# A change to a kernel

A Trainium2 kernel in raw Bass. Each change is traced through the code before it is run; then its result is given, and at the end why.

## The inputs

From the reference program:

~~~python
D_MODEL = 1024
BATCH = 1
SEQ = 512
DEPTH = 1
CONV_WIDTH = D_MODEL
CONV_K = 3
HEAD_DIM = 64
N_Q_HEADS = 8
N_KV_HEADS = 2
GQA_GROUP = N_Q_HEADS // N_KV_HEADS
WINDOW = 128
BLOCK = WINDOW
ROPE_THETA = 10000.0
Q_WIDTH = N_Q_HEADS * HEAD_DIM
KV_WIDTH = N_KV_HEADS * HEAD_DIM
D_FF = 2816
FFN_CONV_K = 3
EPS = 1e-5
IN_SIZES = (CONV_WIDTH, CONV_WIDTH, CONV_WIDTH, Q_WIDTH, KV_WIDTH, KV_WIDTH, D_MODEL, D_MODEL)
IN_WIDTH = sum(IN_SIZES)
IN_SPLITS = tuple(int(c) for c in np.cumsum(IN_SIZES)[:-1])
N_SB_HEADS = 8
N_FOX_HEADS = 8
SB_WIDTH = N_SB_HEADS * HEAD_DIM
FOX_WIDTH = N_FOX_HEADS * HEAD_DIM
MIX_WIDTH = SB_WIDTH + FOX_WIDTH
IN_WIDTH_2 = 3 * SB_WIDTH + 3 * FOX_WIDTH + N_FOX_HEADS
BLOCK_Q = 128
N_MOD = 9
EPS_2 = 1e-6
_drawn_inputs = setup_inputs
def setup_inputs(seed=0):
    out = dict(first_inputs(seed))
    for name, value in second_inputs(seed + 1).items():
        if name != "x":
            out[name + "_2"] = value
    return out
def setup_inputs(seed=0):
    import zlib
    import numpy as np
    out = dict(_drawn_inputs(seed))
    spreads = {}
    factors = {'b_attn_out': 4.341,
     'sinks': 5.548,
     'norm_ffn_w': 3.777,
     'ffn_conv_b': 5.4,
     'b_mod_2': 3.639,
     'g_ffn1_2': 6.342,
     'g_mix_2': 4.565,
     'g_q_2': 8.0,
     'g_k_2': 8.0,
     'g_ffn2_2': 7.942}
    for name, (base, spread) in spreads.items():
        noise = np.random.default_rng([zlib.crc32(name.encode()), seed]).standard_normal(out[name].shape)
        drawn = base * np.exp(spread * noise) if base else spread * noise
        out[name] = jnp.asarray(drawn.astype(out[name].dtype))
    for name, factor in factors.items():
        out[name] = (out[name] * factor).astype(out[name].dtype)
    return out
~~~

## The kernel

This version passes the check below. Parts that the changes do not touch are left out, as marked.

~~~python
from contextlib import ExitStack
import numpy as np
import concourse.bass as bass
from concourse import mybir
from concourse.alu_op_type import AluOpType as ALU
ACT = mybir.ActivationFunctionType
F32 = mybir.dt.float32
F32R = mybir.dt.float32r
I32 = mybir.dt.int32
AX_X = mybir.AxisListType.X
P = 128
SEQ = 512
TB = SEQ // P
D_MODEL = 1024
KC = D_MODEL // P
HEAD_DIM = 64
# ... lines 17 to 19 left out
N_SWA_HEADS = 8
IN1 = dict(cb=0, cc=1024, cx=2048, q=3072, k=3584, v=3712, gc=3840, ga=4864)
IN2 = dict(sq=0, sk=512, sv=1024, fq=1536, fk=2048, fv=2560, ff=3072)
N_FOX = 8
N_MOD = 9
# ... lines 25 to 28 left out
EPS1 = 1e-5
EPS2 = 1e-6
# ... lines 31 to 37 left out
SLOTS = 4
LN_EXP = "natural_log_exp_and_others"
# ... lines 40 to 44 left out
PACKED = ((0, 0, 512), (1, 512, 384), (2, 896, 384))
ATT_BANKS = ((2, 3, 4), (5, 6, 7))
N_STEPS = 8
N_SB = 4
HEAD_ORDER = (0, 1, 2, 3, 6, 4, 5, 7)
OPEN_STRIPS = 3
AUX = 7
# ... lines 52 to 61 stand in the diff
    _r = _t * P
    for _name, _n in _tile:
        VEC[_name] = _r
# ... lines 65 to 72 stand in the diff
    U[name] = len(UNITS)
    UNITS.extend(strips)
stage_units("qkv", [("w_in", IN1["q"] + c * P, 0, KC) for c in range(6)])
stage_units("conv", [("w_in", IN1[s] + t * P, 0, KC) for t in range(KC) for s in ("cc", "cx", "cb", "gc")])
# ... lines 77 to 87 left out
stage_units("gate_f", [("w_in_2", IN2["ff"] + N_FOX - P, 0, KC)])
stage_units("proj", [("w_in_2", IN2[s] + t * P, 0, KC) for names in (("sq", "sk", "sv"), ("fq", "fk", "fv")) for t in range(4) for s in names])
stage_units("w_o", [("w_o_2", t * P, 0, KC) for t in range(KC)])
# ... lines 91 to 97 stand in the diff
        Y_FILL[_f, _p] = 16 + _f * FF_TILES + sum(FF_PARTS[:_p])
def constants():
    c = np.zeros((P, N_CONST), np.float32)
    p, f = np.arange(P)[:, None], np.arange(P)[None, :]
    half = HEAD_DIM // 2
    c[:, C_IDENT:C_IDENT + P] = p == f
    c[:, C_ROT:C_ROT + P] = np.where(f % HEAD_DIM < half, -1.0 * (p == f + half), 1.0 * (p == f - half))
# ... lines 105 to 119 left out
def f32(t):
    return t.bitcast(F32)
def two_blocks(nc, d, out):
    ctx = ExitStack()
    with ctx:
        def sb(name, shape, dt=F32, stack=ctx):
            return stack.enter_context(nc.sbuf_tensor(name, shape, dt))
        def sem(name):
            return ctx.enter_context(nc.semaphore(name))
        w_hi = [sb(f"w_hi{n}", [P, KC, P], F32R) for n in range(SLOTS)]
        with ExitStack() as r0:
            w_raw = [sb(f"w_raw{n}", [P, KC, P], F32, r0) for n in range(SLOTS)]
        with ExitStack() as r0:
            w_lo = [sb(f"w_lo{n}", [P, KC, P], F32R, r0) for n in range(SLOTS)]
            ctx.push(r0.pop_all())
        x = sb("x", [P, KC, SEQ])
        vec = sb("vec", [P, 3 * P])
        consts = sb("consts", [P, N_CONST])
        ident = consts[:, C_IDENT:C_IDENT + P]
        ident_r = sb("ident_r", [P, P], F32R)
        ones = sb("ones", [P, P])
# ... lines 141 to 143 left out
        ones_neg = sb("ones_neg", [P, P], F32R)
        ones_r = sb("ones_r", [P, P], F32R)
        small = sb("small", [P, 40])
        sink_c = sb("sink_c", [P, N_SWA_HEADS])
        bf_c = sb("bf_c", [P, N_FOX])
        mod = sb("mod", [P, MOD_TILES])
        gains = sb("gains", [P, 6 * KC])
        c_act = sb("c_act", [P, KC])
        ssum = sb("ssum", [P, SEQ])
        rstd = sb("rstd", [P, SEQ])
        t_a = [sb(f"t_a{n}", [P, SEQ + 2]) for n in range(2)]
        t_b = [sb(f"t_b{n}", [P, SEQ]) for n in range(2)]
        sb("align", [P, 112])
        u_hi = sb("u_hi", [P, KC, SEQ], F32R)
        u_lo = sb("u_lo", [P, KC, SEQ], F32R)
        with ExitStack() as r1:
            heads = sb("heads", [P, 6, SEQ], F32, r1)
            fq, fk, nf = (sb(n, [P, SEQ], F32, r1) for n in ("fq", "fk", "nf"))
# ... lines 162 to 167 stand in the diff
        with ExitStack() as r2:
            x_in = sb("x_in", [P, TB, D_MODEL], F32, r2)
            vec_rows = sb("vec_rows", [P, 3, P], F32, r2)
        with ExitStack() as r2:
            mod_raw = [sb(f"mod_raw{n}", [P, D_MODEL], F32, r2) for n in range(MOD_RING)]
        with ExitStack() as r2:
# ... lines 174 to 188 left out
        with ExitStack() as r3:
            q_hi = sb("q_hi", [P, 2, SEQ], F32R, r3)
# ... lines 191 to 196 left out
            with ExitStack() as r4:
# ... lines 198 to 200 left out
            ctx.push(r3.pop_all())
        ps = ctx.enter_context(nc.psum_tensor("ps", [P, 8, SEQ], F32))
        att = (att_a, att_b)
# ... lines 204 to 212 stand in the diff
        squared, summed, total_done, rstd_set = (sem(n) for n in ("squared", "summed", "total_done", "rstd_set"))
        normed, u_hi_set, u_lo_set, x_updated = (sem(n) for n in ("normed", "u_hi_set", "u_lo_set", "x_updated"))
        hidden_set, y_hi_set, y_lo_set, hidden_act = (sem(n) for n in ("hidden_set", "y_hi_set", "y_lo_set", "hidden_act"))
        hidden_pre = sem("hidden_pre")
        rotated, roped, v_turned, v_set, k_copied, kv_set = (
            sem(n) for n in ("rotated", "roped", "v_turned", "v_set", "k_copied", "kv_set"))
        q_hi_set, q_lo_set, v_hi_set, v_lo_set = (sem(n) for n in ("q_hi_set", "q_lo_set", "v_hi_set", "v_lo_set"))
        w_scored, w_peak, w_exped, w_prob, w_turned, w_valued, w_out = (
            sem(n) for n in ("w_scored", "w_peak", "w_exped", "w_prob", "w_turned", "w_valued", "w_out"))
        p_hi_set, p_lo_set = sem("p_hi_set"), sem("p_lo_set")
        o_hi_set, o_lo_set, gated, g_set, ga_set, at_set = (
            sem(n) for n in ("o_hi_set", "o_lo_set", "gated", "g_set", "ga_set", "at_set"))
        mod_in = [sem(f"mod_in{n}") for n in range(MOD_RING)]
        mod_taken, mod_turned, mod_set = sem("mod_taken"), sem("mod_turned"), sem("mod_set")
        f_set, f_turned, f_sum, f_log, f_exp, fc_summed, fc_set, fc_turned, nf_set, aux_set = (
            sem(n) for n in ("f_set", "f_turned", "f_sum", "f_log", "f_exp", "fc_summed", "fc_set", "fc_turned", "nf_set", "aux_set"))
        proj_v, pv_turned = sem("proj_v"), sem("pv_turned")
# ... lines 230 to 237 left out
        def bank(b):
            return ps[:, b, :]
        def ubank(u):
            return ps[:, 3 if u == U["w_o"] + 2 else u % 2, :]
# ... lines 242 to 249 left out
        EPS_COL = {EPS1: small[:, 0:1], EPS2: small[:, 1:2]}
        v_t = t_a[0][:, 2:2 + SEQ]
        pos32 = t_a[0][:, 2:2 + SEQ]
        ang, rnd, cos_t, sin_t = att_a[:, 0:SEQ], att_a[:, SEQ:2 * SEQ], att_b[:, 0:SEQ], att_b[:, SEQ:2 * SEQ]
        w_mod = d["w_mod_2"][0]
        out_tok = out[0].rearrange("(t p) n -> p t n", p=P)
        GAIN = {"mix": lambda c: vcol("norm_mix_w", c), "ffn0": lambda c: vcol("norm_ffn_w", c)}
        SHIFT = {"mix": None, "ffn0": None}
        for _s, _name in enumerate(("ffn1", "mix2", "ffn2")):
# ... lines 259 to 277 stand in the diff
                    if m < MOD_RING:
                        e.wait_ge(hidden_set, KC)
                    else:
                        e.wait_ge(mod_taken, m - MOD_RING + 1)
                    e.dma_start(mod_raw[m % MOD_RING][:, :], w_mod[k * P:(k + 1) * P, s0:s0 + D_MODEL]).then_inc(mod_in[m % MOD_RING], 16)
        def scalar(e):
            own = [0]
            def after_own(ins):
                ins.then_inc(act_own, 1)
                own[0] += 1
                e.wait_ge(act_own, own[0])
            cut = [0]
            def cut_hi(u):
                if u >= N_UNITS or u < cut[0]:
                    return
                assert u == cut[0]
                cut[0] += 1
                n_k = UNITS[u][3]
                e.wait_ge(raw_in[u % SLOTS], 16 * (u // SLOTS + 1))
                e.activation(w_hi[u % SLOTS][:, 0:n_k, :], w_raw[u % SLOTS][:, 0:n_k, :], ACT.Copy).then_inc(hi_cut, 1)
            def squares(which, ready):
                n0 = SQ[which] * KC
                for c in range(KC):
                    ready(c)
                    if n0 + c >= 2:
                        e.wait_ge(summed, n0 + c - 1)
                    e.activation(t_b[c % 2][:, :], x[:, c, :], ACT.Square).then_inc(squared, 1)
            def root(which):
                e.preload_act_table_set(LN_EXP)
                e.wait_ge(total_done, SQ[which] + 1)
                after_own(e.activation(rstd[:, :], bank(AUX), ACT.Ln, bias=EPS_COL[EPS_OF[which]], scale=1.0 / D_MODEL))
                e.activation(rstd[:, :], rstd[:, :], ACT.Exp, scale=-0.5).then_inc(rstd_set, 1)
            def norm(which, first_unit):
                cut_hi(first_unit + 2)
                root(which)
# ... lines 313 to 319 stand in the diff
                                 bias=SHIFT[which](c) if SHIFT[which] else 0.0).then_inc(u_hi_set, 1)
            def residual(u0, which=None):
                for c in range(KC):
                    u = u0 + c
                    cut_hi(u + 2)
                    if which:
                        e.wait_ge(bank_read[u % 2], u // 2 + 1)
# ... lines 327 to 367 stand in the diff
                e.wait_ge(k_copied, 2)
                e.activation(k1[:, kv, :], bank(2 + kv), ACT.Copy).then_inc(kv_set, 1)
            def stage_heads(n, q_src, k_src, v_src):
                for h in range(2):
                    rows = slice(HEAD_DIM * h, HEAD_DIM * (h + 1))
                    e.activation(q_hi[rows, h, :], q_src[rows, :], ACT.Copy, scale=SCALE).then_inc(q_hi_set, 1)
                e.activation(k_hi[:, 0, :], k_src, ACT.Copy).then_inc(q_hi_set, 1)
                if v_src is not None:
                    stage_values(v_src)
            def stage_values(v_src):
                for h in range(2):
                    cols = slice(HEAD_DIM * h, HEAD_DIM * (h + 1))
                    e.activation(v_hi[:, :, h, cols], v_src(h), ACT.Copy).then_inc(v_hi_set, 1)
            def win_exp(n, head):
                nm, den, es = small[:, 8:12], small[:, 12:16], small[:, 16:20]
                e.wait_ge(w_peak, n + 1)
                for b in range(TB):
                    reg = ps[:, 2 + b // 2, (b % 2) * W_N:(b % 2 + 1) * W_N]
                    e.activation(att_a[:, b * W_N:(b + 1) * W_N], reg, ACT.Exp, bias=nm[:, b:b + 1], accum_out=den[:, b:b + 1])
                e.activation(es, nm, ACT.Exp, bias=sink_c[:, head:head + 1]).then_inc(w_exped, 1)
            def win_cut(n):
                e.wait_ge(w_turned, n + 1)
                for b, at, w in ((4, 0, 512), (5, 512, 384)):
                    e.activation(w_p_hi[:, at:at + w], ps[:, b, 0:w], ACT.Copy).then_inc(p_hi_set, 1)
            e.wait_ge(row_landed, 32)
            for r in range(4):
                for j in range(2):
                    t = 2 * r + j
                    for s, sec in enumerate(("cc", "cx", "cb", "gc")):
                        step = 4 * j + s
                        u = U["conv"] + 4 * t + s
# ... lines 399 to 409 left out
                        if step == 5:
                            e.wait_ge(w_valued, 2 * r + 2)
                            e.activation(q1[:, r, :], bank(O_BANK), ACT.Copy).then_inc(w_out, 1)
# ... lines 413 to 478 left out
            def stage_q(q_src, n0):
                for h in range(2):
                    rows = slice(HEAD_DIM * h, HEAD_DIM * (h + 1))
# ... lines 482 to 484 left out
            def stage_k_each(k_src):
                for h in range(2):
                    rows = slice(HEAD_DIM * h, HEAD_DIM * (h + 1))
# ... lines 488 to 512 left out
            def fox_exp(i, n):
# ... lines 514 to 516 left out
                for b in range(TB):
                    j = TB - 1 - b
                    ins = e.activation(att[n][:, TRI_OFF[j]:TRI_OFF[j] + TRI_N[j]], tri(slot_banks(i, n), j), ACT.Exp,
                                       bias=nm[:, b:b + 1], accum_out=den[:, b:b + 1])
# ... lines 521 to 648 left out
        def vector(e):
            own = [0]
            def after_own(ins):
                ins.then_inc(dve_own, 1)
                own[0] += 1
                e.wait_ge(dve_own, own[0])
            cut = [0]
            def cut_lo(u):
                if u >= N_UNITS or u < cut[0]:
                    return
                assert u == cut[0]
                cut[0] += 1
                n_k = UNITS[u][3]
                e.wait_ge(hi_cut, u + 1)
                e.tensor_tensor(w_lo[u % SLOTS][:, 0:n_k, :], w_raw[u % SLOTS][:, 0:n_k, :], f32(w_hi[u % SLOTS][:, 0:n_k, :]), ALU.subtract).then_inc(lo_cut, 1)
            def add_square(which, c):
                n = SQ[which] * KC + c
                e.wait_ge(squared, n + 1)
                if c == 0:
                    if SQ[which]:
                        e.wait_ge(total_done, SQ[which])
                    e.tensor_copy(ssum[:, :], t_b[0][:, :]).then_inc(summed, 1)
                else:
                    e.wait_ge(summed, n)
# ... lines 673 to 679 stand in the diff
                    if SHIFT[which] is None:
                        e.tensor_tensor(u_lo[:, c, :], t_b[c % 2][:, :], f32(u_hi[:, c, :]), ALU.subtract).then_inc(u_lo_set, 1)
                    else:
                        e.scalar_tensor_tensor(out=u_lo[:, c, :], in0=t_b[c % 2][:, :], scalar=SHIFT[which](c), in1=f32(u_hi[:, c, :]),
                                               op0=ALU.add, op1=ALU.subtract).then_inc(u_lo_set, 1)
                cut_lo(first_unit + 2)
                e.wait_ge(rstd_set, SQ[which] + 1)
                e.wait_ge(summed, SQ[which] * KC + KC)
                for c in range(KC):
                    if c >= 2:
                        low(c - 2)
                        e.wait_ge(u_lo_set, f * KC + c - 1)
                    e.scalar_tensor_tensor(out=t_b[c % 2][:, :], in0=x[:, c, :], scalar=GAIN[which](c), in1=rstd[:, :],
                                           op0=ALU.mult, op1=ALU.mult).then_inc(normed, 1)
                low(KC - 2)
                low(KC - 1)
# ... lines 696 to 708 left out
            def mod_chunk(m):
# ... lines 710 to 714 left out
                if k == 0:
                    e.tensor_scalar(acc, r, c_act[:, 0:1], None, ALU.mult).then_inc(mod_taken, 1)
                else:
                    e.wait_ge(mod_taken, m)
                    e.scalar_tensor_tensor(out=acc, in0=r, scalar=c_act[:, k:k + 1], in1=acc, op0=ALU.mult, op1=ALU.add).then_inc(mod_taken, 1)
            def conv(dst, src, w_col, last_sem, bias=None):
                if bias is None:
                    after_own(e.tensor_scalar(dst, src[:, 2:2 + SEQ], w_col(2), None, ALU.mult))
                else:
# ... lines 724 to 748 stand in the diff
            for table, turn, add in ((sin_t, 0.0, 0.0), (cos_t, 0.25, TWO_PI / 4)):
                after_own(e.tensor_scalar(rnd, ang, 1.0 / TWO_PI, turn, ALU.mult, ALU.add))
                after_own(e.tensor_scalar(rnd, rnd, ROUND, None, ALU.add))
                after_own(e.tensor_scalar(rnd, rnd, ROUND, None, ALU.subtract))
                after_own(e.scalar_tensor_tensor(out=table, in0=rnd, scalar=-PI_A, in1=ang, op0=ALU.mult, op1=ALU.add))
                after_own(e.scalar_tensor_tensor(out=table, in0=rnd, scalar=-PI_B, in1=table, op0=ALU.mult, op1=ALU.add))
                if add:
                    after_own(e.tensor_scalar(table, table, add, None, ALU.add))
                e.tensor_scalar(table, table, 3.141592, -3.141592, ALU.min, ALU.max).then_inc(angle_set, 1)
            def rope(c):
                dst = q1[:, c, :] if c < 4 else k1[:, 0, :]
                e.wait_ge(rotated, c + 1)
                e.wait_ge(tables_set, 2)
# ... lines 762 to 769 left out
            def stage_heads(n, q_src, k_src, v_src):
                for h in range(2):
                    rows = slice(HEAD_DIM * h, HEAD_DIM * (h + 1))
# ... lines 773 to 784 left out
            def win_peak(n, head):
# ... lines 786 to 789 left out
                e.tensor_scalar(nm, mx, sink_c[:, head:head + 1], -1.0, ALU.max, ALU.mult).then_inc(w_peak, 1)
            def win_divide(n):
# ... lines 792 to 794 left out
                after_own(e.reciprocal(den, den))
                for b in range(TB):
                    w = att_a[:, b * W_N:(b + 1) * W_N]
                    ins = e.tensor_scalar(w, w, den[:, b:b + 1], None, ALU.mult)
                ins.then_inc(w_prob, 1)
            def cut_banks(pieces, n0):
                for i, (b, at, w) in enumerate(pieces):
                    e.wait_ge(p_hi_set, n0 + i + 1)
                    e.tensor_tensor(w_p_lo[:, at:at + w], ps[:, b, 0:w], f32(w_p_hi[:, at:at + w]), ALU.subtract).then_inc(p_lo_set, 1)
            e.wait_ge(row_landed, 32)
            for r in range(4):
                for j in range(2):
                    t = 2 * r + j
                    for s, sec in enumerate(("cc", "cx", "cb", "gc")):
                        step = 4 * j + s
                        u = U["conv"] + 4 * t + s
# ... lines 811 to 822 left out
                        if sec == "cx":
                            e.wait_ge(unit_done, u + 1)
                            e.wait_ge(bank_read[(u - 1) % 2], (u - 1) // 2 + 1)
                            e.scalar_tensor_tensor(out=t_a[j][:, 2:2 + SEQ], in0=ubank(u), scalar=vcol("b_in", IN1["cx"] // P + t), in1=y,
                                                   op0=ALU.add, op1=ALU.mult).then_inc(bank_read[u % 2], 1)
# ... lines 828 to 832 left out
                            e.scalar_tensor_tensor(out=y, in0=ubank(u), scalar=vcol("b_in", IN1["cb"] // P + t), in1=y,
                                                   op0=ALU.add, op1=ALU.mult).then_inc(bank_read[u % 2], 1)
# ... lines 835 to 839 left out
            for c in range(KC):
                u = U["conv_out"] + c
                cut_lo(u + 2)
                e.wait_ge(unit_done, u + 1)
                e.wait_ge(bank_read[(U["conv"] + 31) % 2], (U["conv"] + 31) // 2 + 1)
                e.tensor_tensor(g_conv[:, c, :], g_conv[:, c, :], ubank(u), ALU.mult).then_inc(bank_read[u % 2], 1)
            for t in range(KC):
# ... lines 847 to 849 left out
                cut_lo(u + 3)
                e.wait_ge(unit_done, u + 2)
                e.wait_ge(bank_read[u % 2], u // 2 + 1)
                e.scalar_tensor_tensor(out=t_a[j][:, 2:2 + SEQ], in0=ubank(u + 1), scalar=vcol("b_attn_out", t), in1=t_b[j][:, :],
                                       op0=ALU.add, op1=ALU.mult).then_inc(bank_read[(u + 1) % 2], 1)
                e.wait_ge(bank_read[(u + 1) % 2], (u + 1) // 2 + 1)
                e.tensor_tensor(t_b[j][:, :], t_a[j][:, 2:2 + SEQ], g_conv[:, t, :], ALU.add).then_inc(hidden_set, 1)
# ... lines 857 to 862 stand in the diff
                    u0 = U[f, "up", part]
                    y0 = Y_FILL[f, part]
                    for t in range(tiles):
# ... lines 866 to 868 left out
                        cut_lo(u + 2)
# ... lines 870 to 873 left out
                        e.wait_ge(unit_done, u + 2)
# ... lines 875 to 878 left out
                        e.tensor_tensor(t_b[j][:, :], t_b[j][:, :], ubank(u + 1), ALU.mult).then_inc(bank_read[(u + 1) % 2], 1)
# ... lines 880 to 893 left out
                after_own(e.tensor_tensor(mod[:, t0:t1], ps[:, b, t0:t1], vec[:, VEC["b_mod_2"] + t0:VEC["b_mod_2"] + t1], ALU.add))
# ... lines 895 to 904 left out
                    e.scalar_tensor_tensor(out=x[:, c, :], in0=x[:, c, :], scalar=vcol("norm_final_w", c), in1=rstd[:, :],
                                           op0=ALU.mult, op1=ALU.mult).then_inc(x_updated, 1)
# ... lines 907 to 922 left out
            def stage_q(q_src, n0):
                e.wait_ge(st_q_hi, n0 + 2)
                for h in range(2):
                    rows = slice(HEAD_DIM * h, HEAD_DIM * (h + 1))
# ... lines 927 to 932 left out
            def stage_k_each(k_src, n0):
                for h in range(2):
                    rows = slice(HEAD_DIM * h, HEAD_DIM * (h + 1))
# ... lines 936 to 949 left out
            def sb_cut(n, ready, n0):
                first = own[0]
                for k in range(4):
                    if k < 3:
                        _, at, w = PACKED[k]
# ... lines 955 to 957 left out
                    if k:
                        _, at, w = PACKED[k - 1]
# ... lines 960 to 993 left out
            def stage_normed(i):
                n0 = staged(i - 1)
# ... lines 996 to 1038 left out
            for i in range(N_SB, N_STEPS):
# ... lines 1040 to 1059 left out
                if i + 2 == N_STEPS:
                    for pos in range(4):
                        fill_head(pos)
                    e.wait_ge(u_hi_set, FILL["heads"] * KC + 5)
                    e.tensor_tensor(u_lo[:, i, :], bank(slot_banks(i, 0)[0]), f32(u_hi[:, i, :]), ALU.subtract).then_inc(u_lo_set, 1)
                stage_v(i + 1)
                if i + 2 == N_STEPS:
                    for pos in range(5, 7):
                        fill_head(pos)
            residual(U["w_o"], lambda c: factor(1, c), "ffn2")
            norm("ffn2", U[2, "up", 0])
# ... lines 1071 to 1082 stand in the diff
            e.memset(f_wide[:, :, :], 0.0).then_inc(pool_set, 1)
            for t in (k_hi, k_lo):
                e.memset(f32(t[:, 1, :]), 0.0).then_inc(pool_set, 1)
# ... lines 1086 to 1095 left out
            e.wait_ge(pool_set, 9 + 7)
# ... lines 1097 to 1109 left out
            for c in range(KC):
                src = out_sb[:, c, :]
# ... lines 1112 to 1114 left out
        def tensor(e):
            def mm(out_, lhsT, rhs, start, stop=True, skip=False):
                return e.matmul(out_, lhsT, rhs, start=start, stop=stop, skip_group_check=skip)
            def turn(out_, in_, n=P):
                return e.transpose(out_, in_, consts[0:n, C_IDENT:C_IDENT + n])
            def three(out_, left, right, start, stop, skip=False):
                mm(out_, left[0], right[0], start, skip, skip=skip and not start)
                mm(out_, left[0], right[1], False, skip, skip=skip)
                return mm(out_, left[1], right[0], False, stop or skip, skip=skip)
# ... lines 1124 to 1134 left out
            def keep_busy(n, b=2):
                for _ in range(n):
                    mm(ps[:, b, 0:2 * P], ones_r[:, :], mask_win[:, :], True, True)
            def unit_pair(u, acts, ready):
                for v in (u, u + 1):
                    e.wait_ge(lo_cut, v + 1)
                    if v >= 2:
                        e.wait_ge(bank_read[v % 2], v // 2)
                for k in range(KC):
                    e.wait_ge(ready[0], ready[1] + k + 1)
                    for v in (u, u + 1):
                        c = v % SLOTS
                        ins = three(ubank(v), (w_hi[c][:, k, :], w_lo[c][:, k, :]), (acts[0][:, k, :], acts[1][:, k, :]), k == 0, k == KC - 1)
                        if k == KC - 1:
                            ins.then_inc(unit_done, 1)
            u_act, y_act, o_act = (u_hi, u_lo), (y_hi, y_lo), (o_hi, o_lo)
# ... lines 1151 to 1189 stand in the diff
            for tb in range(TB):
# ... lines 1191 to 1196 stand in the diff
                e.wait_ge(q_lo_set, 3 * r + 3)
                if n:
                    e.wait_ge(w_exped, n)
                else:
                    e.wait_ge(kv_set, 2)
                for b in range(TB):
                    reg = ps[:, 2 + b // 2, (b % 2) * W_N:(b % 2 + 1) * W_N]
# ... lines 1204 to 1209 left out
            def win_turn(n):
# ... lines 1211 to 1213 left out
                for j in range(TB):
                    for b in range(j, min(j + 2, TB)):
                        src = att_a[:, b * W_N + (0 if b > j else P):b * W_N + (P if b > j else W_N)]
# ... lines 1217 to 1219 left out
            def win_values(n, r, h):
# ... lines 1221 to 1224 left out
                for j in range(TB):
                    w = min(2, TB - j) * P
                    at = j * W_N
                    ins = three(ps[:, O_BANK, j * P:j * P + w], (v_hi[:, j, h, :], v_lo[:, j, h, :]), (w_p_hi[:, at:at + w], w_p_lo[:, at:at + w]),
                                h == 0 and j == 0, True, skip=True)
                ins.then_inc(w_valued, 1)
            e.wait_ge(const_set, 1)
            e.wait_ge(v_set, 1)
            e.wait_ge(rstd_set, 1)
            for r in range(4):
                for step in range(8):
                    if step in (1, 3):
                        if step == 3:
                            win_values(2 * r, r, 0)
                        win_scores(2 * r + step // 2, r, step // 2)
# ... lines 1240 to 1453 left out
~~~

## The check

Each version is built for the chip and then run in the instruction-level simulator with its race detector on. The run must end, and the outputs must be finite and agree with the reference within bounds. A version can fail by a data race, a semaphore race, a deadlock, NaN or inf, wrong values, a read of memory that it has not written, or a refusal by the build. The simulator fills memory that was never written with NaN and refuses most reads of bytes that still belong to an earlier tile.

## Change 1, to the kernel above

~~~diff
--- before.py
+++ after.py
@@ -52,10 +52,9 @@
 O_BANK = 7
 W_N = 2 * P
 VEC_TILES = (
-    (("norm_mix_w", 8), ("b_in", 46), ("conv_mix_w", 24), ("b_attn_out", 8), ("norm_ffn_w", 8),
-     ("norm_final_w", 8), ("g_ffn1_2", 8), ("g_mix_2", 8), ("g_ffn2_2", 8)),
+    (("norm_mix_w", 8), ("b_in", 46), ("conv_mix_w", 24)),
     (("ffn_conv_w", 3 * FF_TILES), ("ffn_conv_b", FF_TILES), ("g_q_2", 4), ("g_k_2", 4), ("c_2", 8)),
-    (("b_mod_2", N_MOD * KC),),
+    (("b_mod_2", N_MOD * KC), ("b_attn_out", 8), ("norm_ffn_w", 8), ("norm_final_w", 8), ("g_ffn1_2", 8), ("g_mix_2", 8), ("g_ffn2_2", 8)),
 )
 VEC = {}
 for _t, _tile in enumerate(VEC_TILES):
@@ -65,8 +64,11 @@
         _r += _n
 VEC_ROWS = [sum(n for _, n in tile) for tile in VEC_TILES]
 N_VEC = sum(len(tile) for tile in VEC_TILES)
-C_IDENT, C_ROT, C_DUP, C_TRIU, C_TRIN, C_HEADS, C_LE, C_GT, C_FREQ = 0, 128, 256, 512, 640, 768, 896, 1024, 1152
-N_CONST = C_FREQ + 1
+C_IDENT, C_FREQ, C_ROT, C_DUP, C_TRIU, C_TRIN, C_HEADS, C_LE, C_GT = 0, 128, 192, 320, 576, 704, 832, 960, 1088
+N_FIRST = C_FREQ + 1
+N_CONST = C_GT + P
+HALF = SEQ // 2
+TURN_BANKS = 5
 UNITS = []
 U = {}
 def stage_units(name, strips):
@@ -91,7 +93,7 @@
 ffn_units(2, "w2_gate_2", 0, "w2_up_2", 0, "w2_down_2")
 N_UNITS = len(UNITS)
 FILL = {"mix": 0, "ffn0": 1, "ffn1": 2, "mix2": 3, "heads": 4, "ffn2": 5}
-SQ = {"mix": 0, "ffn0": 1, "final": 2, "ffn1": 3, "mix2": 4, "ffn2": 5}
+SQ = {"ffn0": 0, "final": 1, "ffn1": 2, "mix2": 3, "ffn2": 4}
 Y_FILL = {"conv": 0, "merge": 8}
 for _f in range(3):
     for _p in range(3):
@@ -162,6 +164,8 @@
             f_wide = sb("f_wide", [P, TB, P], F32, r1)
             gate = sb("gate", [P, 3 * TB * N_FOX], F32, r1)
         with ExitStack() as r1:
+            x_norm = sb("x_norm", [P, TB, D_MODEL], F32, r1)
+        with ExitStack() as r1:
             y_hi = sb("y_hi", [P, KC, SEQ], F32R, r1)
             y_lo = sb("y_lo", [P, KC, SEQ], F32R, r1)
             ctx.push(r1.pop_all())
@@ -204,9 +208,12 @@
         raw_in = [sem(f"raw_in{n}") for n in range(SLOTS)]
         hi_cut, lo_cut, unit_done = sem("hi_cut"), sem("lo_cut"), sem("unit_done")
         bank_read = [sem(f"bank_read{n}") for n in range(2)]
-        const_in, x_landed, vec_landed, pos_landed, row_landed = (
-            sem(n) for n in ("const_in", "x_landed", "vec_landed", "pos_landed", "row_landed"))
+        first_in, const_in, pos_landed, row_landed = (sem(n) for n in ("first_in", "const_in", "pos_landed", "row_landed"))
+        x_landed = [sem(f"x_landed{tb}") for tb in range(TB)]
+        vec_landed = [sem(f"vec_landed{t}") for t in range(len(VEC_TILES))]
         x_turned, x_set, vec_turned, vec_set = (sem(n) for n in ("x_turned", "x_set", "vec_turned", "vec_set"))
+        warm_set, row_root, row_scaled, half_turned, half_hi, half_lo = (
+            sem(n) for n in ("warm_set", "row_root", "row_scaled", "half_turned", "half_hi", "half_lo"))
         pool_set, const_set, tables_set = sem("pool_set"), sem("const_set"), sem("tables_set")
         angle_set, silu_c_set = sem("angle_set"), sem("silu_c_set")
         act_own, dve_own, pe_own = sem("act_own"), sem("dve_own"), sem("pe_own")
@@ -259,19 +266,45 @@
             GAIN[_name] = lambda c, s=_s: gains[:, s * KC + c:s * KC + c + 1]
             SHIFT[_name] = lambda c, s=_s: mod[:, 3 * s * KC + c:3 * s * KC + c + 1]
         EPS_OF = {"mix": EPS1, "ffn0": EPS1, "final": EPS1, "ffn1": EPS2, "mix2": EPS2, "ffn2": EPS2}
+        ssq, row_r = small[:, 32:36], small[:, 36:40]
+        def half(h):
+            return slice(h * HALF, (h + 1) * HALF)
+        def half_bank(h, c):
+            return ps[:, 2 + (h * KC + c) % TURN_BANKS, 0:HALF]
         def factor(s, c):
             return gains[:, (3 + s) * KC + c:(3 + s) * KC + c + 1]
         MOD_CUTS = (0, 36, 48, 60, MOD_TILES)
         MOD_BANK = (6, 5, 4, 4)
+        def load_vec(e, t):
+            for name, n in VEC_TILES[t]:
+                r = VEC[name] - t * P
+                src = d[name]
+                axes = "abcd"[:len(src.shape)]
+                flat = src.rearrange(" ".join(axes) + " -> (" + " ".join(axes) + ")") if len(axes) > 1 else src
+                e.dma_start(vec_rows[r:r + n, t, :], flat.rearrange("(r p) -> r p", p=P)).then_inc(vec_landed[t], 16)
         def sync(e):
-            e.dma_start(consts[:, :], d["consts"]).then_inc(const_in, 16)
             x_tok = d["x"][0].rearrange("(t p) n -> p t n", p=P)
-            for tb in range(TB):
-                e.dma_start(x_in[:, tb, :], x_tok[:, tb, :]).then_inc(x_landed, 16)
-            for u in range(N_UNITS):
-                if u >= SLOTS:
-                    e.wait_ge(unit_done, u - SLOTS + 1)
+            def load_x(tb):
+                e.dma_start(x_in[:, tb, :], x_tok[:, tb, :]).then_inc(x_landed[tb], 16)
+            def load_strip(u):
                 e.dma_start(w_raw[u % SLOTS][:, 0:UNITS[u][3], :], strip(u)).then_inc(raw_in[u % SLOTS], 16)
+            e.dma_start(consts[:, 0:N_FIRST], d["consts"][:, 0:N_FIRST]).then_inc(first_in, 16)
+            load_x(0)
+            load_x(1)
+            load_strip(0)
+            load_x(2)
+            load_strip(1)
+            load_x(3)
+            e.dma_start(consts[:, C_ROT:N_CONST], d["consts"][:, C_ROT:N_CONST]).then_inc(const_in, 16)
+            load_strip(2)
+            load_strip(3)
+            for t in range(1, len(VEC_TILES)):
+                load_vec(e, t)
+            e.dma_start(sink_c[:, :], d["sinks"].broadcast_to([P, N_SWA_HEADS])).then_inc(row_landed, 16)
+            e.dma_start(bf_c[:, :], d["b_f_2"].broadcast_to([P, N_FOX])).then_inc(row_landed, 16)
+            for u in range(SLOTS, N_UNITS):
+                e.wait_ge(unit_done, u - SLOTS + 1)
+                load_strip(u)
                 m = u - U["mix_out"] - MOD_LAG
                 if 0 <= m < MOD_CHUNKS:
                     k, s0 = m % KC, (m // KC) * D_MODEL
@@ -313,7 +346,7 @@
                 if first_unit:
                     e.wait_ge(unit_done, first_unit)
                 f = FILL[which]
-                n0 = [FILL[n] for n in ("mix", "ffn0", "ffn1", "mix2", "ffn2")].index(f) * KC
+                n0 = [FILL[n] for n in ("ffn0", "ffn1", "mix2", "ffn2")].index(f) * KC
                 for c in range(KC):
                     e.wait_ge(normed, n0 + c + 1)
                     e.activation(u_hi[:, c, :], t_b[c % 2][:, :], ACT.Identity,
@@ -327,41 +360,56 @@
                         if c >= 2:
                             e.wait_ge(summed, SQ[which] * KC + c - 1)
                         e.activation(t_b[c % 2][:, :], x[:, c, :], ACT.Square).then_inc(squared, 1)
-            for t, tile in enumerate(VEC_TILES):
-                for name, n in tile:
-                    r = VEC[name] - t * P
-                    src = d[name]
-                    axes = "abcd"[:len(src.shape)]
-                    flat = src.rearrange(" ".join(axes) + " -> (" + " ".join(axes) + ")") if len(axes) > 1 else src
-                    e.dma_start(vec_rows[r:r + n, t, :], flat.rearrange("(r p) -> r p", p=P)).then_inc(vec_landed, 16)
+            load_vec(e, 0)
             e.dma_start(pos32.bitcast(I32), d["positions"].broadcast_to([P, SEQ])).then_inc(pos_landed, 16)
-            e.dma_start(sink_c[:, :], d["sinks"].broadcast_to([P, N_SWA_HEADS])).then_inc(row_landed, 16)
-            e.dma_start(bf_c[:, :], d["b_f_2"].broadcast_to([P, N_FOX])).then_inc(row_landed, 16)
+            def row_norm(tb):
+                if tb == 0:
+                    e.wait_ge(pool_set, 2)
+                e.wait_ge(x_landed[tb], 16)
+                after_own(e.activation(x_norm[:, tb, :], x_in[:, tb, :], ACT.Square, accum_out=ssq[:, tb:tb + 1]))
+                after_own(e.activation(row_r[:, tb:tb + 1], ssq[:, tb:tb + 1], ACT.Ln, bias=EPS_COL[EPS1], scale=1.0 / D_MODEL))
+                e.activation(row_r[:, tb:tb + 1], row_r[:, tb:tb + 1], ACT.Exp, scale=-0.5).then_inc(row_root, 1)
+            def first_hi(h, c):
+                if (h, c) == (0, 0):
+                    e.wait_ge(vec_set, 1)
+                e.wait_ge(half_turned, h * KC + c + 1)
+                e.activation(u_hi[:, c, half(h)], half_bank(h, c), ACT.Copy, scale=GAIN["mix"](c)).then_inc(half_hi if h == 0 else u_hi_set, 1)
+            e.preload_act_table_set(LN_EXP)
+            row_norm(0)
+            row_norm(1)
+            cut_hi(0)
+            for c in range(5):
+                first_hi(0, c)
+            row_norm(2)
+            for c in range(5, KC):
+                first_hi(0, c)
+            cut_hi(1)
+            row_norm(3)
             for c in range(KC):
-                e.wait_ge(x_turned, c + 1)
-                e.activation(x[:, c, :], bank(2 + c % 4), ACT.Copy).then_inc(x_set, 1)
-            squares("mix", lambda c: e.wait_ge(x_set, c + 1))
+                first_hi(1, c)
+            cut_hi(2)
+            cut_hi(3)
             e.wait_ge(vec_set, 3)
             e.activation(c_act[:, :], vec[:, VEC["c_2"]:VEC["c_2"] + KC], ACT.Silu).then_inc(silu_c_set, 1)
-            cut_hi(0)
-            cut_hi(1)
-            e.wait_ge(pool_set, 3 + 4 + 2)
-            norm("mix", 0)
-            for n in range(2):
-                e.wait_ge(angle_set, n + 1)
-                table = (sin_t, cos_t)[n]
-                e.activation(table, table, ACT.Sin).then_inc(tables_set, 1)
             for c in range(6):
                 u = U["qkv"] + c
                 cut_hi(u + 2)
                 e.wait_ge(unit_done, u + 1)
                 if c == 0:
-                    e.wait_ge(vec_turned, 3)
-                    e.wait_ge(x_turned, KC)
+                    e.wait_ge(vec_turned, len(VEC_TILES))
+                if c == 1:
+                    for n in range(2):
+                        e.wait_ge(angle_set, n + 1)
+                        table = (sin_t, cos_t)[n]
+                        e.activation(table, table, ACT.Sin).then_inc(tables_set, 1)
                 dst = q1[:, c, :] if c < 4 else (k1[:, 0, :] if c == 4 else v_t)
                 if c == 5:
                     e.wait_ge(angle_set, 2)
                 e.activation(dst, ubank(u), ACT.Identity, bias=vcol("b_in", IN1["q"] // P + c)).then_inc(bank_read[u % 2], 1)
+                if c < 4:
+                    for v in (2 * c, 2 * c + 1):
+                        e.wait_ge(x_turned, v + 1)
+                        e.activation(x[:, v, :], bank(2 + v % 2), ACT.Copy).then_inc(x_set, 1)
             e.wait_ge(v_turned, 1)
             e.activation(v1[:, :, :], bank(6).rearrange("p (t n) -> p t n", n=P), ACT.Copy).then_inc(v_set, 1)
             for kv in range(2):
@@ -673,7 +721,7 @@
                     e.tensor_tensor(ssum[:, :], ssum[:, :], t_b[c % 2][:, :], ALU.add).then_inc(summed, 1)
             def norm(which, first_unit):
                 f = FILL[which]
-                order = [FILL[n] for n in ("mix", "ffn0", "ffn1", "mix2", "ffn2")].index(f)
+                order = [FILL[n] for n in ("ffn0", "ffn1", "mix2", "ffn2")].index(f)
                 n0 = order * KC
                 def low(c):
                     e.wait_ge(u_hi_set, f * KC + c + 1)
@@ -724,25 +772,46 @@
                     after_own(e.tensor_scalar(dst, src[:, 2:2 + SEQ], w_col(2), bias, ALU.mult, ALU.add))
                 after_own(e.scalar_tensor_tensor(out=dst, in0=src[:, 1:1 + SEQ], scalar=w_col(1), in1=dst, op0=ALU.mult, op1=ALU.add))
                 e.scalar_tensor_tensor(out=dst, in0=src[:, 0:SEQ], scalar=w_col(0), in1=dst, op0=ALU.mult, op1=ALU.add).then_inc(last_sem, 1)
+            e.wait_ge(pool_set, 1)
+            e.tensor_copy(ones_r[:, :], ones[:, :]).then_inc(warm_set, 1)
+            e.wait_ge(vec_turned, 1)
+            e.tensor_copy(vec[:, 0:VEC_ROWS[0]], ps[:, 7, 0:VEC_ROWS[0]]).then_inc(vec_set, 1)
+            def scale_row(tb):
+                e.wait_ge(row_root, tb + 1)
+                e.tensor_scalar(x_norm[:, tb, :], x_in[:, tb, :], row_r[:, tb:tb + 1], None, ALU.mult).then_inc(row_scaled, 1)
+            def first_lo(h, c):
+                e.wait_ge(half_hi if h == 0 else u_hi_set, c + 1)
+                e.scalar_tensor_tensor(out=u_lo[:, c, half(h)], in0=half_bank(h, c), scalar=GAIN["mix"](c), in1=f32(u_hi[:, c, half(h)]),
+                                       op0=ALU.mult, op1=ALU.subtract).then_inc(half_lo if h == 0 else u_lo_set, 1)
+            scale_row(0)
+            scale_row(1)
+            e.wait_ge(vec_set, 1)
+            cut_lo(0)
+            for c in range(5):
+                first_lo(0, c)
+            scale_row(2)
+            for c in range(5, KC):
+                first_lo(0, c)
+            cut_lo(1)
+            scale_row(3)
+            for c in range(KC):
+                first_lo(1, c)
+            cut_lo(2)
+            for t in range(1, len(VEC_TILES)):
+                rows = VEC_ROWS[t]
+                e.wait_ge(vec_turned, len(VEC_TILES))
+                e.tensor_copy(vec[:, t * P:t * P + rows], ps[:, 7, t * P:t * P + rows]).then_inc(vec_set, 1)
+            cut_lo(3)
             e.wait_ge(const_in, 16)
-            e.wait_ge(pool_set, 3)
+            e.wait_ge(pool_set, 5)
             e.tensor_copy(ident_r[:, :], ident)
             e.tensor_copy(mask_win[:, 0:P], consts[:, C_LE:C_LE + P])
             e.tensor_copy(mask_win[:, P:2 * P], consts[:, C_GT:C_GT + P])
             e.tensor_scalar(mask_first[:, 0:P], ones[:, :], MASKED, None, ALU.mult)
             e.tensor_copy(mask_first[:, P:2 * P], consts[:, C_GT:C_GT + P])
             e.tensor_copy(tri_neg[:, :], consts[:, C_TRIN:C_TRIN + P])
-            e.tensor_scalar(ones_neg[:, :], ones[:, :], -1.0, None, ALU.mult)
-            e.tensor_copy(ones_r[:, :], ones[:, :]).then_inc(const_set, 1)
-            e.wait_ge(vec_turned, 3)
-            for t, rows in enumerate(VEC_ROWS):
-                e.tensor_copy(vec[:, t * P:t * P + rows], ps[:, 6, t * P:t * P + rows]).then_inc(vec_set, 1)
-            for c in range(KC):
-                add_square("mix", c)
-            cut_lo(0)
-            cut_lo(1)
-            e.wait_ge(vec_set, 3)
-            norm("mix", 0)
+            e.tensor_scalar(ones_neg[:, :], ones[:, :], -1.0, None, ALU.mult).then_inc(const_set, 1)
+            e.wait_ge(first_in, 16)
             e.wait_ge(pos_landed, 16)
             after_own(e.tensor_copy(ang, pos32.bitcast(I32)))
             after_own(e.tensor_scalar(ang, ang, consts[:, C_FREQ:C_FREQ + 1], None, ALU.mult))
@@ -857,6 +926,7 @@
                 e.wait_ge(y_hi_set, Y_FILL["merge"] + t + 1)
                 e.tensor_tensor(y_lo[:, t, :], t_b[j][:, :], f32(y_hi[:, t, :]), ALU.subtract).then_inc(y_lo_set, 1)
             e.wait_ge(silu_c_set, 1)
+            e.wait_ge(x_set, KC)
             residual(U["mix_out"], None, "ffn0")
             def ffn(f, gain=None, last=None, final=False):
                 for part, tiles in enumerate(FF_PARTS):
@@ -1071,12 +1141,12 @@
             ffn(2, lambda c: factor(2, c))
         def gpsimd(e):
             e.memset(ones[:, :], 1.0).then_inc(pool_set, 1)
+            e.memset(small[:, 0:1], EPS1).then_inc(pool_set, 1)
+            e.memset(small[:, 1:2], EPS2).then_inc(pool_set, 1)
             e.memset(t_a[0][:, 0:2], 0.0).then_inc(pool_set, 1)
             e.memset(t_a[1][:, 0:2], 0.0).then_inc(pool_set, 1)
             for t in (q_hi, q_lo, v_hi, v_lo):
                 e.memset(f32(t[:]), 0.0).then_inc(pool_set, 1)
-            e.memset(small[:, 0:1], EPS1).then_inc(pool_set, 1)
-            e.memset(small[:, 1:2], EPS2).then_inc(pool_set, 1)
             e.wait_ge(mod_turned, 4)
             for t in (q_hi, q_lo, v_hi, v_lo):
                 e.memset(f32(t[:]), 0.0).then_inc(pool_set, 1)
@@ -1151,39 +1221,80 @@
             def total(which):
                 e.wait_ge(summed, (SQ[which] + 1) * KC)
                 mm(bank(AUX), ones[:, :], ssum[:, :], True, True).then_inc(total_done, 1)
-            e.wait_ge(const_in, 16)
-            e.wait_ge(x_landed, 16 * TB)
-            for c in range(KC):
-                b = 2 + c % 4
-                if c >= 4:
-                    e.wait_ge(x_set, c - 3)
-                for tb in range(TB):
-                    ins = turn(ps[:, b, tb * P:(tb + 1) * P], x_in[:, tb, c * P:(c + 1) * P])
-                ins.then_inc(x_turned, 1)
-            e.wait_ge(vec_landed, 16 * N_VEC)
-            for t, rows in enumerate(VEC_ROWS):
-                turn(ps[:, 6, t * P:t * P + rows], vec_rows[0:rows, t, :], rows).then_inc(vec_turned, 1)
-            e.wait_ge(pool_set, 1)
-            e.wait_ge(const_set, 1)
-            e.wait_ge(x_set, KC)
-            keep_busy(40)
-            total("mix")
-            keep_busy(40)
+            def warm_up(n):
+                for _ in range(n):
+                    mm(ps[:, 0, 0:P], ones_r[:, :], ones_r[:, :], True, True)
+            def turn_half(tb, c):
+                n = tb // 2 * KC + c
+                if n >= TURN_BANKS:
+                    v = n - TURN_BANKS + 1
+                    if v <= KC:
+                        e.wait_ge(half_lo, v)
+                    else:
+                        e.wait_ge(u_lo_set, v - KC)
+                ins = turn(half_bank(tb // 2, c)[:, tb % 2 * P:(tb % 2 + 1) * P], x_norm[:, tb, c * P:(c + 1) * P])
+                if tb % 2:
+                    ins.then_inc(half_turned, 1)
+            def half_strip(u, h, k):
+                if k == 0 and h == 0:
+                    e.wait_ge(lo_cut, u + 1)
+                e.wait_ge(half_lo if h == 0 else u_lo_set, k + 1)
+                ins = three(ubank(u)[:, half(h)], (w_hi[u][:, k, :], w_lo[u][:, k, :]), (u_hi[:, k, half(h)], u_lo[:, k, half(h)]), k == 0, k == KC - 1)
+                if k == KC - 1 and h == 1:
+                    ins.then_inc(unit_done, 1)
+            e.wait_ge(warm_set, 1)
+            warm_up(20)
+            e.wait_ge(first_in, 16)
+            e.wait_ge(vec_landed[0], 16 * len(VEC_TILES[0]))
+            turn(ps[:, 7, 0:VEC_ROWS[0]], vec_rows[0:VEC_ROWS[0], 0, :], VEC_ROWS[0]).then_inc(vec_turned, 1)
+            for tb in range(2):
+                e.wait_ge(row_scaled, tb + 1)
+                for c in range(TURN_BANKS):
+                    turn_half(tb, c)
+                warm_up(8)
+            for k in range(KC):
+                half_strip(0, 0, k)
+                if TURN_BANKS + k < KC:
+                    turn_half(0, TURN_BANKS + k)
+                    turn_half(1, TURN_BANKS + k)
+            for k in range(KC):
+                half_strip(1, 0, k)
+                if k in (1, 5):
+                    tb = 2 + k // 5
+                    e.wait_ge(row_scaled, tb + 1)
+                    for c in range(TURN_BANKS):
+                        turn_half(tb, c)
+            for k in range(KC):
+                half_strip(0, 1, k)
+                if TURN_BANKS + k < KC:
+                    turn_half(2, TURN_BANKS + k)
+                    turn_half(3, TURN_BANKS + k)
+            for t in range(1, len(VEC_TILES)):
+                e.wait_ge(vec_landed[t], 16 * len(VEC_TILES[t]))
+                e.wait_ge(vec_set, 1)
+                rows = VEC_ROWS[t]
+                turn(ps[:, 7, t * P:t * P + rows], vec_rows[0:rows, t, :], rows).then_inc(vec_turned, 1)
+            for k in range(KC):
+                half_strip(1, 1, k)
             def rotate(c):
                 dst = q1[:, c, :] if c < 4 else k1[:, 0, :]
                 u = U["qkv"] + c
                 e.wait_ge(bank_read[u % 2], u // 2 + 1)
-                if c < 2:
-                    e.wait_ge(x_set, KC)
-                else:
+                if c == 0:
+                    e.wait_ge(const_in, 16)
+                if c >= 2:
                     e.wait_ge(roped, c - 1)
                 mm(bank(4 + c % 2), consts[:, C_ROT:C_ROT + P], dst, True, True).then_inc(rotated, 1)
-            unit_pair(U["qkv"], u_act, (u_lo_set, FILL["mix"] * KC))
             for c in range(1, 6):
                 if c > 1:
                     unit(U["qkv"] + c, u_act)
-                if c:
-                    rotate(c - 1)
+                rotate(c - 1)
+                if c < 5:
+                    for v in (2 * c - 2, 2 * c - 1):
+                        e.wait_ge(x_set, max(v - 1, 0))
+                        for tb in range(TB):
+                            ins = turn(ps[:, 2 + v % 2, tb * P:(tb + 1) * P], x_in[:, tb, v * P:(v + 1) * P])
+                        ins.then_inc(x_turned, 1)
             u = U["qkv"] + 5
             e.wait_ge(bank_read[u % 2], u // 2 + 1)
             e.wait_ge(vec_set, 3)
@@ -1191,6 +1302,7 @@
                 ins = turn(ps[:, 6, tb * P:(tb + 1) * P], v_t[:, tb * P:(tb + 1) * P])
             ins.then_inc(v_turned, 1)
             e.wait_ge(roped, 5)
+            e.wait_ge(x_set, KC)
             for kv in range(2):
                 mm(bank(2 + kv), consts[:, C_DUP + kv * P:C_DUP + (kv + 1) * P], k1[:, 0, :], True, True).then_inc(k_copied, 1)
             def win_scores(n, r, h):
~~~

### Trace

1. The diff in order.
- VEC_TILES: regrouped, giving 78, 104 and 120 rows.
- Constants: columns reordered; N_FIRST = 129, N_CONST = 1216, TURN_BANKS = 5.
- SQ: loses "mix", and the others shift down by one.
- `x_norm`: new, in a freed region that `y_hi`/`y_lo` take next.
- Semaphores: `first_in`, four `x_landed`, three `vec_landed`, `warm_set`, `row_root`, `row_scaled`, `half_turned`, `half_hi`, `half_lo`.
- Helpers and sync: `half_bank` on banks 2 to 6, `load_vec`, reordered loads.
- Scalar: row norms and halves replace squares("mix") and norm("mix", 0); `x` is copied from banks 2 and 3 inside the qkv loop.
- Vector: row scaling, low halves, late constant casts; `x_set` wait before the mix_out residual.
- gpsimd: eps memsets move ahead of the `t_a` memsets.
- Tensor: half transposes and half strips; total("mix") goes; late x transposes.

2. Constants. `consts[:, 0:129]` covers the identity and frequency columns, and `consts[:, 192:1216]` covers C_ROT to the end of C_GT (1088 + 128 = 1216). Columns 129 to 191 stay unwritten, but no printed name reaches them. Identity users wait `first_in` 16, the casts wait `const_in` 16, and rotate(0) waits `const_in` 16. These reads are covered.

3. Vector rows. 8+46+24 = 78, 66+22+4+4+8 = 104 and 72+48 = 120, all within 128. Tile 0 is turned into bank 7 columns 0 to 77 after `vec_landed[0]` reaches 16*3. Could the turns of tiles 1 and 2 collide with the Vector copy of tile 0? PE waits `vec_set` 1 first, and Vector reads tiles 1 and 2 only after `vec_turned` 3, so bank 7 has no overlap.

4. Half transposes, with n = 8h + c. n = 0 to 4 use banks 2 to 6 without a wait. n = 5 returns to bank 2 after `half_lo` 1. n = 12 waits `half_lo` 8, n = 13 waits `u_lo_set` 1, and n = 15 waits `u_lo_set` 3. Vector reads each bank after Scalar's `half_hi` or `u_hi_set`, so the low increment proves both reads finished. `half_turned` counts 5 after tb = 1, then 6, 7, 8, then 13 after tb = 3, then 16, matching `h * KC + c + 1`.

5. Can the opening lock? Scalar runs row_norm(0), row_norm(1), cut_hi(0), then five first_hi. Vector runs scale_row(0), scale_row(1), cut_lo(0), then five first_lo. PE's half_strip(0, 0, 0) needs `lo_cut` 1 and `half_lo` 1, both available. It then turns c = 5 and feeds first_hi(0, 5). row_norm(2) follows only five Scalar highs. PE at strip 1, k = 1 needs `row_scaled` 3, and at k = 5 needs 4; scale_row(3) follows cut_lo(1) and needs nothing later from PE. `vec_set` 3 needs `vec_turned` 3, which comes after strip 0's second half; Scalar has done all its halves and cut_hi(3) by then. The opening drains.

6. Accumulation. Strip 0's first half ends at k = 7 before its second half starts in bank 0; likewise strip 1 in bank 1. The Trainium skill's PSUM page says a first matmul clears bits over the whole bank, not data, so the finished half keeps its sums.

7. Late x transposes. v = 0, 1 use banks 2 and 3; for v = 2, `x_set` 1 is awaited, and for v = 7, `x_set` 6. Scalar copies pairs after each q write. The copy for c = 3 needs `x_turned` 8, issued in PE's c = 4 trip after unit 4 and rotate(3). Unit 4 reuses bank 0 and for that bank can need only the bank read of c = 2, and rotate(3) needs that of c = 3, which Scalar increments ahead of its `x_turned` 7 wait. Then `x_set` reaches 8. The memory layout that decides whether `q1` shares bytes with `x_in` is left out.

8. Removed blocks and their waits and increments. First, Scalar's `e.wait_ge(pool_set, 3 + 4 + 2)`. It covered the memsets of `q_hi`, `q_lo`, `v_hi`, `v_lo`. Now `pool_set` reads 5 after `t_a[1]` and 9 after `v_lo`; the printed waits are 1, 2 and 5. Scalar's `stage_heads` writes `q_hi` with no printed wait for 6 or more. Whether a left-out line waits is unknown, so this is a possible race on `q_hi`, not a proved one.

9. Second, norm("mix", 0) ran root("mix"), whose last line is `ACT.Exp, scale=-0.5).then_inc(rstd_set, 1)`. The replacement row_norm increments `row_root` instead. Who then uses `rstd_set` 1? Vector's norm waits `SQ[which] + 1`, consistent with the shifted SQ: ffn0 waits 1.

10. PE also has, after win_values and unchanged: `e.wait_ge(const_set, 1)`, `e.wait_ge(v_set, 1)`, `e.wait_ge(rstd_set, 1)`, then `for r in range(4)`. Formerly mix gave the 1 well before. Now the first root is ffn0's, since SQ["ffn0"] = 0.

11. Can ffn0's root run while PE sits there? It waits `total_done` 1. That increment is a PE matmul in `total`, waiting `summed` 8, whose inputs are squares of the x updated by `residual(U["mix_out"], None, "ffn0")`. Those need `unit_done` for the mix_out units, which PE issues after the window and conv loop. PE's queue cannot pass its own wait. Scalar meanwhile enters the conv loop and needs `w_valued` 2 and conv `unit_done` from PE. Vector needs the same conv units. Sync stalls on `unit_done` for later strips. No printed increment of `rstd_set` escapes the ring.

12. Could the other two waits hide it? `const_set` and `v_set` both reach 1: the casts need only `const_in` and `pool_set` 5, and `v_t` is turned after `vec_set` 3. PE therefore arrives at `rstd_set`, with value 0 and target 1.

13. Weighing. The ring PE → `rstd_set` → Scalar root → `total_done` → PE exists on every schedule. The `q_hi` race rests on unseen lines, though it could be reported before the stall if nothing hidden closes it. The forecast is a hang at PE's stale `rstd_set` wait before the window loop.

Verdict before the run: it deadlocks (chance of passing: 3 in 100).

### Result

The version failed with a data race.

~~~text
RaceCondition: Single-core race (core 0)
WRITE(q_hi) without proper synchronization with prior op WRITE(q_hi) which is Pool instruction #10, but this WRITE is only synchronized with Pool instructions through #9.
Prior Instruction I-5489 :  PL Memset out=[dt.float32@q_hi_set:[[1024, 128], [1, 1024]]] mode=Const constant=0  update:S[pool_set]++1
Current Instruction I-954 : ACT Activation wait:S[v_set]>=1 out=[dt.float32r@q_hi_set:[[1024, 64], [1, 512]]] in=[dt.float32@q1_set:[[2048, 64], [1, 512]], 0, 0.125, 0] func=ActivationFunctionType.Copy  update:S[q_hi_set]++1
~~~

## Trying a fix

Step 8 found this: the Activation writes `q_hi` through `q_hi_set`, ordered through Pool #9, likely `pool_set` 5, while the Memset is #10. Scalar needs `pool_set` 9 back, which also covers `v_hi`. Steps 9 to 13 give PE's stale `rstd_set` 1 wait; it goes too.

~~~diff
--- before.py
+++ after.py
@@ -392,4 +392,5 @@
             e.wait_ge(vec_set, 3)
             e.activation(c_act[:, :], vec[:, VEC["c_2"]:VEC["c_2"] + KC], ACT.Silu).then_inc(silu_c_set, 1)
+            e.wait_ge(pool_set, 9)
             for c in range(6):
                 u = U["qkv"] + c
@@ -1343,5 +1344,4 @@
             e.wait_ge(const_set, 1)
             e.wait_ge(v_set, 1)
-            e.wait_ge(rstd_set, 1)
             for r in range(4):
                 for step in range(8):
~~~

Pool reaches 9 before its first printed wait, so Scalar cannot stall there. Dropping `rstd_set` 1 breaks the ring. That wait likely guarded bank 7 between the mix root and `win_values`; now Vector's `vec` copies are the last printed readers there, and PE awaits `vec_set` 3 before turning `v_t`. The main risk is another stale mix count in a left-out line, or a late-transpose hazard with bytes shared by `x_in`. Chance of passing: 72 in 100.

The patched version passed the check.

The patched version passed in the simulator, not on a chip. The patch cures the `q_hi` race. The restored wait stands before Scalar's `qkv` loop, so that loop and every later Scalar write, the `q_hi` and `v_hi` copies included, come after the nine memsets. The calls of `stage_heads`, and the waits before Vector's writes of `q_lo` and `v_lo`, stand in left-out lines; for those the passing run is the evidence. The change is otherwise kept. The two edits ran only together, so neither is proven alone. What the `rstd_set` wait guarded remains a guess at left-out lines.

## Why change 1 failed

The deciding rule comes from the message: a write must be synchronized with another engine's earlier write to the same bytes. Before the change, Scalar's `e.wait_ge(pool_set, 3 + 4 + 2)` supplied that order for the staging buffers. Vector's staging could inherit it through `u_hi_set` in `norm("mix", 0)`.

The second fault has its own rule: a wait must be reachable by an increment that does not itself depend on getting past that wait. PE's `e.wait_ge(rstd_set, 1)` was met by the mix root, which the change removed.

On a chip the engines run independently, so nothing orders the zeroing before the copy. The memsets have no wait in front and would probably finish early, so actual damage is unclear and was not run.

The trace in hindsight. Step 8 found the reported fault. Step 13 granted that the race could be reported before the stall, but ranked it below the hang because it rested on unseen lines, and the verdict named the hang. What can be reached without passing the hang decides instead. Scalar's copy needs `v_set` 1, which PE enables before its own `e.wait_ge(rstd_set, 1)`, so the write to `q_hi` is reached without passing the hang.

Step 8 also called the printed waits 1, 2 and 5. It missed `e.wait_ge(pool_set, 9 + 7)`, which stands in `gpsimd` and protects nothing here. Step 2 says that identity users wait for `first_in` 16, but Vector's `ident_r` cast reads the identity before Vector's own `first_in` wait. Its order comes through `vec_turned`, which PE increments after waiting for `first_in` 16, so the read is covered all the same.

The ring of steps 9 to 12 follows from the printed lines, but the failing run stopped before showing it. The patched version does not have it, because PE no longer waits for `rstd_set` there.

To carry over. When a removed startup block held a semaphore wait, recount which buffers that value covered, including engines that inherited it. With a race and a hang found, ask whether the racing instruction is reached without passing the hang: if it is, the race is reported and not the hang.
